# FFN output projection rewritten as blocked seven-product (Strassen-Winograd) rounds, with right operands precomputed into DRAM and streamed through a tile ring

A Trainium2 kernel in Tile, reviewed for correctness before it was run.

## The reference

~~~python
import math
import jax, jax.numpy as jnp
from jax import lax
import numpy as np
D_MODEL = 1024
BATCH = 1
SEQ = 1024
DEPTH = 1
CHUNK = 64
Q_BLOCK = 128
EPS = 1e-6
CONV_WIDTH = D_MODEL
CONV_KERNEL = 31
GLA_HEADS = 4
GLA_DK = D_MODEL // 2 // GLA_HEADS
GLA_DV = D_MODEL // GLA_HEADS
GLA_RANK = 16
GLA_GATE_NORM = 16.0
DIFF_HEADS = 8
DIFF_HD = D_MODEL // DIFF_HEADS // 2
DIFF_VD = 2 * DIFF_HD
FFN_HIDDEN = -(-8 * D_MODEL // (3 * 256)) * 256
IN_SPLITS = (
    CONV_WIDTH, CONV_WIDTH,
    GLA_HEADS * GLA_DK, GLA_HEADS * GLA_DK,
    GLA_HEADS * GLA_DV, GLA_HEADS * GLA_DV,
    GLA_RANK,
    DIFF_HEADS * 2 * DIFF_HD, DIFF_HEADS * 2 * DIFF_HD,
    DIFF_HEADS * DIFF_VD,
    D_MODEL, D_MODEL, D_MODEL,
)
IN_OFFSETS = tuple(sum(IN_SPLITS[:i + 1]) for i in range(len(IN_SPLITS) - 1))
IN_WIDTH = sum(IN_SPLITS)
kernel_name = 'hybrid_conv_gla_diffattn_streaming'
def rms_norm(x, g):
    xf = x.astype(jnp.float32)
    y = xf * lax.rsqrt(jnp.mean(xf * xf, axis=-1, keepdims=True) + EPS)
    return (y * g.astype(jnp.float32)).astype(x.dtype)
def layer_norm(x, g, b):
    xf = x.astype(jnp.float32)
    mu = jnp.mean(xf, axis=-1, keepdims=True)
    xc = xf - mu
    y = xc * lax.rsqrt(jnp.mean(xc * xc, axis=-1, keepdims=True) + EPS)
    return (y * g.astype(jnp.float32) + b.astype(jnp.float32)).astype(x.dtype)
def conv_module(a, gate, w_dw, ln_g, ln_b, w_pw):
    u = a * jax.nn.sigmoid(gate)
    rhs = w_dw[:, None, :].astype(u.dtype)
    u = lax.conv_general_dilated(
        u, rhs, window_strides=(1,), padding=[(CONV_KERNEL - 1, 0)],
        dimension_numbers=('NWC', 'WIO', 'NWC'), feature_group_count=CONV_WIDTH)
    u = jax.nn.silu(layer_norm(u, ln_g, ln_b))
    return u @ w_pw
def gla(q, k, v, og, f_low, w_f_up, b_f, norm_g):
    bsz, seq, _ = q.shape
    n = seq // CHUNK
    dt = v.dtype
    f32 = jnp.float32
    q = q.reshape(bsz, n, CHUNK, GLA_HEADS, GLA_DK).astype(f32) * (GLA_DK ** -0.5)
    k = k.reshape(bsz, n, CHUNK, GLA_HEADS, GLA_DK).astype(f32)
    v = v.reshape(bsz, n, CHUNK, GLA_HEADS, GLA_DV).astype(f32)
    logf = jax.nn.log_sigmoid((f_low @ w_f_up + b_f).astype(f32)) / GLA_GATE_NORM
    g = jnp.cumsum(logf.reshape(bsz, n, CHUNK, GLA_HEADS, GLA_DK), axis=2)
    g_last = g[:, :, -1:]
    q_g = q * jnp.exp(g)
    k_g = k * jnp.exp(-g)
    k_d = k * jnp.exp(g_last - g)
    causal = jnp.tril(jnp.ones((CHUNK, CHUNK), dtype=bool))
    att = jnp.einsum('bnihd,bnjhd->bnhij', q_g, k_g)
    att = jnp.where(causal, att, 0.0)
    o_intra = jnp.einsum('bnhij,bnjhv->bnihv', att, v)
    u = jnp.einsum('bnjhd,bnjhv->nbhdv', k_d, v)
    decay = jnp.exp(g_last[:, :, 0]).transpose(1, 0, 2, 3)
    def step(s, inp):
        dec, un = inp
        return dec[..., None] * s + un, s
    s0 = jnp.zeros((bsz, GLA_HEADS, GLA_DK, GLA_DV), f32)
    _, s_prev = lax.scan(step, s0, (decay, u))
    o_inter = jnp.einsum('bnihd,nbhdv->bnihv', q_g, s_prev)
    o = rms_norm(o_intra + o_inter, norm_g)
    o = o.reshape(bsz, seq, GLA_HEADS * GLA_DV).astype(dt)
    return o * jax.nn.silu(og)
def diff_attention(q, k, v, lq1, lk1, lq2, lk2, norm_g, lambda_init):
    bsz, seq, _ = q.shape
    f32 = jnp.float32
    q = q.reshape(bsz, seq, DIFF_HEADS, 2, DIFF_HD)
    k = k.reshape(bsz, seq, DIFF_HEADS, 2, DIFF_HD)
    v = v.reshape(bsz, seq, DIFF_HEADS, DIFF_VD)
    lam = (jnp.exp(jnp.sum(lq1.astype(f32) * lk1.astype(f32)))
           - jnp.exp(jnp.sum(lq2.astype(f32) * lk2.astype(f32))) + lambda_init)
    nqb = seq // Q_BLOCK
    qb = q.reshape(bsz, nqb, Q_BLOCK, DIFF_HEADS, 2, DIFF_HD).transpose(1, 0, 2, 3, 4, 5)
    key_chunk = jnp.arange(seq) // CHUNK
    scale = DIFF_HD ** -0.5
    def block(args):
        qi, idx = args
        s = jnp.einsum('bqhtd,bkhtd->bhtqk', qi, k, preferred_element_type=f32) * scale
        q_chunk = (idx * Q_BLOCK + jnp.arange(Q_BLOCK)) // CHUNK
        mask = key_chunk[None, :] <= q_chunk[:, None]
        s = jnp.where(mask, s, -jnp.inf)
        p = jax.nn.softmax(s, axis=-1)
        pd = p[:, :, 0] - lam * p[:, :, 1]
        return jnp.einsum('bhqk,bkhv->bqhv', pd.astype(v.dtype), v)
    o = lax.map(block, (qb, jnp.arange(nqb)))
    o = o.transpose(1, 0, 2, 3, 4).reshape(bsz, seq, DIFF_HEADS, DIFF_VD)
    o = rms_norm(o, norm_g) * (1.0 - lambda_init)
    return o.reshape(bsz, seq, DIFF_HEADS * DIFF_VD)
def setup_inputs(seed: int = 0) -> dict:
    key = jax.random.key(seed)
    ks = jax.random.split(key, 20)
    f32 = jnp.float32
    L, D = DEPTH, D_MODEL
    def nrm(k, shape, scale):
        return jax.random.normal(k, shape, f32) * scale
    return {
        'x': nrm(ks[0], (BATCH, SEQ, D), 1.0),
        'norm_mix_g': 1.0 + nrm(ks[1], (L, D), 0.02),
        'w_in': nrm(ks[2], (L, D, IN_WIDTH), D ** -0.5),
        'conv_dw': nrm(ks[3], (L, CONV_KERNEL, CONV_WIDTH), CONV_KERNEL ** -0.5),
        'conv_ln_g': 1.0 + nrm(ks[4], (L, CONV_WIDTH), 0.02),
        'conv_ln_b': nrm(ks[5], (L, CONV_WIDTH), 0.02),
        'w_conv_out': nrm(ks[6], (L, CONV_WIDTH, D), CONV_WIDTH ** -0.5),
        'gla_wf_up': nrm(ks[7], (L, GLA_RANK, GLA_HEADS * GLA_DK), GLA_RANK ** -0.5),
        'gla_bf': nrm(ks[8], (L, GLA_HEADS * GLA_DK), 0.1),
        'gla_norm_g': 1.0 + nrm(ks[9], (L, GLA_DV), 0.02),
        'diff_lq1': nrm(ks[10], (L, DIFF_HD), 0.1),
        'diff_lk1': nrm(ks[11], (L, DIFF_HD), 0.1),
        'diff_lq2': nrm(ks[12], (L, DIFF_HD), 0.1),
        'diff_lk2': nrm(ks[13], (L, DIFF_HD), 0.1),
        'diff_norm_g': 1.0 + nrm(ks[14], (L, DIFF_VD), 0.02),
        'w_out': nrm(ks[15], (L, D, D), D ** -0.5),
        'norm_ffn_g': 1.0 + nrm(ks[16], (L, D), 0.02),
        'w_ffn_in': nrm(ks[17], (L, D, 2 * FFN_HIDDEN), D ** -0.5),
        'w_ffn_out': nrm(ks[18], (L, FFN_HIDDEN, D), FFN_HIDDEN ** -0.5),
        'final_norm_g': 1.0 + nrm(ks[19], (D,), 0.02),
    }
def reference(x, norm_mix_g, w_in, conv_dw, conv_ln_g, conv_ln_b, w_conv_out,
              gla_wf_up, gla_bf, gla_norm_g, diff_lq1, diff_lk1, diff_lq2, diff_lk2,
              diff_norm_g, w_out, norm_ffn_g, w_ffn_in, w_ffn_out, final_norm_g):
    for l in range(DEPTH):
        lambda_init = 0.8 - 0.6 * math.exp(-0.3 * l)
        h = rms_norm(x, norm_mix_g[l])
        proj = h @ w_in[l]
        (c_val, c_gate, g_q, g_k, g_v, g_og, g_f, d_q, d_k, d_v,
         m_conv, m_gla, m_diff) = jnp.split(proj, IN_OFFSETS, axis=-1)
        o_conv = conv_module(c_val, c_gate, conv_dw[l], conv_ln_g[l], conv_ln_b[l], w_conv_out[l])
        o_gla = gla(g_q, g_k, g_v, g_og, g_f, gla_wf_up[l], gla_bf[l], gla_norm_g[l])
        o_diff = diff_attention(d_q, d_k, d_v, diff_lq1[l], diff_lk1[l], diff_lq2[l], diff_lk2[l],
                                diff_norm_g[l], lambda_init)
        y = (jax.nn.sigmoid(m_conv) * o_conv + jax.nn.sigmoid(m_gla) * o_gla
             + jax.nn.sigmoid(m_diff) * o_diff)
        x = x + y @ w_out[l]
        h = rms_norm(x, norm_ffn_g[l])
        gate, up = jnp.split(h @ w_ffn_in[l], 2, axis=-1)
        x = x + (jax.nn.silu(gate) * up) @ w_ffn_out[l]
    return rms_norm(x, final_norm_g)
_first_inputs = setup_inputs
def setup_inputs(seed=0):
    import zlib
    import numpy as np
    out = dict(_first_inputs(seed))
    spreads = {}
    factors = {'conv_ln_g': 7.844,
     'conv_ln_b': 8.0,
     'gla_bf': 4.405,
     'gla_norm_g': 8.0,
     'diff_lq1': 8.0,
     'diff_norm_g': 6.996,
     'norm_ffn_g': 4.408,
     'final_norm_g': 2.835}
    for name, (base, spread) in spreads.items():
        noise = np.random.default_rng([zlib.crc32(name.encode()), seed]).standard_normal(out[name].shape)
        drawn = base * np.exp(spread * noise) if base else spread * noise
        out[name] = __import__('jax').numpy.asarray(drawn.astype(out[name].dtype))
    for name, factor in factors.items():
        out[name] = (out[name] * factor).astype(out[name].dtype)
    return out
_narrow_inputs = setup_inputs
def setup_inputs(seed=0):
    out = dict(_narrow_inputs(seed))
    wider = {'conv_ln_g': 3.94,
     'conv_ln_b': 3.66,
     'gla_norm_g': 4.47,
     'diff_lq2': 4.25,
     'diff_norm_g': 3.89,
     'final_norm_g': 3.18}
    for name, times in wider.items():
        mean = out[name].mean()
        out[name] = (mean + times * (out[name] - mean)).astype(out[name].dtype)
    return out
_drawn_inputs = setup_inputs
def setup_inputs(seed=0):
    import zlib
    import numpy as np
    out = dict(_drawn_inputs(seed))
    spreads = {}
    factors = {}
    for name, (base, spread) in spreads.items():
        noise = np.random.default_rng([zlib.crc32(name.encode()), seed]).standard_normal(out[name].shape)
        drawn = base * np.exp(spread * noise) if base else spread * noise
        out[name] = __import__('jax').numpy.asarray(drawn.astype(out[name].dtype))
    for name, factor in factors.items():
        out[name] = (out[name] * factor).astype(out[name].dtype)
    return out
~~~

## The kernel before

This version passed the check below.

Parts that the change does not touch are left out, as marked.

~~~python
import heapq
from collections import deque
import concourse.bass as bass
import concourse.tile as tile
from concourse import mybir
F32 = mybir.dt.float32
F32R = mybir.dt.float32r
U8 = mybir.dt.uint8
AF = mybir.ActivationFunctionType
ALU = mybir.AluOpType
AX = mybir.AxisListType
PSUM = bass.MemoryType.PSUM
DRAM = bass.MemoryType.DRAM
P = 128
S = 1024
D = 1024
KT = D // P
NT = S // P
HALF = 512
TAPS = 31
NH = 4
DK = 128
DV = 256
ND = 8
FT = 22
EPS = 1e-6
NEG = -3.0e38
LAMBDA_INIT = 0.2
O_VAL, O_GATE = 0, 1024
O_GQ, O_GK, O_GV, O_OG, O_F = 2048, 2560, 3072, 4096, 5120
O_DQ = 5136
O_DK, O_DV = O_DQ + 1024, O_DQ + 2048
O_MC, O_MG, O_MD = O_DQ + 3072, O_DQ + 4096, O_DQ + 5120
P_DW, P_MIX, P_LNG, P_LNB, P_BF, P_GN, P_DN = 0, 248, 256, 264, 272, 276, 278
P_END = 279
def units():
# ... lines 37 to 47 left out
    out += [("WO", u) for u in range(4)]
    for j in range(FT // 2):
        out += [("FG", j), ("FU", j)]
    out += [("FO", j) for j in range(FT // 2)]
    return out
UNITS = units()
AHEAD = 7
MIX0, MIX1 = 2, 18
LAG = (3, 3, 3, 3, 4, 4, 4, 4)
SPACE = (2, 2, 2, 2, 2, 2, 3, 3)
TAP_RATE = {"head": 0.0, "blocks": 0.45, "gla": 0.45, "diff": 0.82}
def body(nc, tc, I, out):
    x_d, w_d, wf_d, wfup_d, par_d, lq_d, cst_d, msk_d, ffg_d, fng_d = I
    vec, act, pe, pool, sp = nc.vector, nc.scalar, nc.tensor, nc.gpsimd, nc.sync
    cpool = tc.alloc_tile_pool(name="cpool", bufs=1)
    big = tc.alloc_tile_pool(name="big", bufs=8)
    wp = tc.alloc_tile_pool(name="wp", bufs=2)
    dram = tc.alloc_tile_pool(name="dram", bufs=1, space=DRAM)
    ps = tc.alloc_tile_pool(name="ps", bufs=4, space=PSUM)
    yp = tc.alloc_tile_pool(name="yp", bufs=3)
    cv = tc.alloc_tile_pool(name="cv", bufs=1)
    tp = tc.alloc_tile_pool(name="tp", bufs=8)
    sx = tc.alloc_tile_pool(name="sx", bufs=1)
    y2 = lambda name: yp.tile([P, HALF], F32, tag="y2", name=name)
    s2 = lambda name: sp4.tile([P, HALF], F32, tag="s2", name=name, bufs=4)
    x2_ = lambda name: sx.tile([P, HALF], F32, tag="x2", name=name, bufs=12)
    cst = cpool.tile([P, 2 * P + 8], F32, name="cst")
    par = cpool.tile([P, P_END], F32, name="par")
    msk = cpool.tile([P, P], U8, name="msk")
    sm = cpool.tile([P, 32], F32, name="sm")
    ident = cst[:, 0:P]
    one = cst[:, 2 * P:2 * P + 1].broadcast_to([P, P])
    ones = cst[:, P:2 * P]
    mhalf = cpool.tile([P, 8], F32, name="mhalf")
    vec.memset(mhalf, -0.5)
    c_d = dram.tile([KT, P, S], F32, name="c_d")
    s_d = dram.tile([P, S], F32, name="s_d")
    yg_d = dram.tile([2, P, S], F32, name="yg_d")
    u_d = dram.tile([KT, P, S], F32, name="u_d")
    gt_d = dram.tile([KT, P, S], F32, name="gt_d")
    dg_d = dram.tile([ND, P, S], F32, name="dg_d")
    gg_d = dram.tile([2, P, S], F32, name="gg_d")
    x2_d = dram.tile([NT, P, D], F32, name="x2_d")
    m_d = dram.tile([FT, P, S], F32, name="m_d")
    y_d = dram.tile([KT, P, S], F32, name="y_d")
    g_d = dram.tile([KT, P, S], F32, name="g_d")
    def bank():
        return ps.tile([P, HALF], F32, tag="pb", name="pb", bufs=4)
    def bank2():
        return ps.tile([P, 2 * HALF], F32, tag="sc", name="sc", bufs=2)
    def f(ap):
        return ap.bitcast(F32)
    def stay(op):
        tc.keep_in_program_order(op)
    def hilo(hi, lo, src, pin=False):
        a = act.copy(hi, src)
        b = vec.tensor_tensor(out=lo, in0=src, in1=f(hi), op=ALU.subtract)
        if pin:
            stay(a)
            stay(b)
    def mm3(o, ah, al, bh, bl, start, stop, more=False):
        pe.matmul(o, ah, bh, start=start, stop=False, skip_group_check=more)
        pe.matmul(o, ah, bl, start=False, stop=False, skip_group_check=more)
        pe.matmul(o, al, bh, start=False, stop=stop, skip_group_check=more)
    def rstd(dst, ss, n, width):
        vec.tensor_scalar(out=dst, in0=ss, scalar1=1.0 / n, scalar2=EPS, op0=ALU.mult, op1=ALU.add)
        pool.tensor_tensor(out=dst, in0=dst, in1=mhalf[:, 0:width], op=ALU.pow)
    ready = deque()
    state = {"n": 0, "gen": None}
    def raw_half(i, hf):
        raw = wp.tile([P, 1024], F32, tag="wr", name="wr", bufs=2)
        sp.dma_start(raw, w_d[i, hf])
        return raw
    def like(ap, src):
        return ap if len(src.shape) == 2 else ap.rearrange("p (k n) -> p k n", k=src.shape[1])
    spare = deque()
    def wtiles():
        return [wp.tile([P, 2, HALF], F32R, tag=n, name=n, bufs=4) for n in ("wh", "wl")]
    def operand(src, pin=False):
        if not spare:
            th, tl = wtiles()
            spare.extend((th[:, i, :], tl[:, i, :]) for i in range(2))
        wh, wl = spare.popleft()
        hilo(like(wh, src), like(wl, src), src, pin)
        return wh, wl
    def wide(i, tiles):
        w = []
        ready.append(w)
        for hf in range(2):
            raws = [raw_half(i + a, hf) for a in range(2)]
            for q in range(2):
                th, tl = tiles()
                for a in range(2):
                    c = slice(a * 256, (a + 1) * 256)
                    hilo(th[:, :, c], tl[:, :, c], raws[a][:, q * HALF:(q + 1) * HALF].rearrange("p (k n) -> p k n", k=2))
                    yield
                w += [(th[:, j, :], tl[:, j, :]) for j in range(2)]
# ... lines 145 to 147 left out
    def pieces(i):
        w = []
        ready.append(w)
        for hf in range(2):
            raw = raws0[hf] if i == 0 else raw_half(i, hf)
            for q in range(2):
                w.append(operand(raw[:, q * HALF:(q + 1) * HALF], i == 0))
                yield
    def wfinish():
        if state["gen"] is not None:
            for _ in state["gen"]:
                pass
            state["gen"] = None
    late_w = deque()
    def late_tiles():
        if not late_w:
            th, tl = (big.tile([P, 4, HALF], F32R, tag="big", name=n) for n in ("oh", "ol"))
            late_w.extend([th[:, 2 * i:2 * i + 2, :], tl[:, 2 * i:2 * i + 2, :]] for i in range(2))
        return late_w.popleft()
    def wstart():
        n = state["n"]
        if n < len(UNITS) and UNITS[n][0] not in ("FG", "FU") and not MIX0 <= n < MIX1:
            if UNITS[n][0] == "WO":
                state["gen"] = wide(n, wtiles if UNITS[n][1] == 0 else late_tiles)
                state["n"] += 2
            else:
                state["gen"] = pieces(n)
                state["n"] += 1
    def wpiece():
        if state["gen"] is not None and next(state["gen"], 0) == 0:
            state["gen"] = None
    def unit():
        wfinish()
        if not ready:
            wstart()
            wfinish()
        w = ready.popleft()
        wstart()
        return w
    def wk(w, k, c=slice(0, 256)):
        return tuple(p[:, k % 2 * 256 + c.start:k % 2 * 256 + c.stop] for p in w[k // 2])
    events, clock = [], {"now": 0, "seq": 0, "conv": 0.0, "stage": "head"}
    def spawn(gen, after=0):
        clock["seq"] += 1
        heapq.heappush(events, (clock["now"] + after, clock["seq"], gen))
    def resume():
        due, _, gen = heapq.heappop(events)
        n = next(gen, None)
        if n is not None:
            clock["seq"] += 1
            heapq.heappush(events, (max(due, clock["now"]) + n, clock["seq"], gen))
    conv = {"ready": deque(), "next": deque(), "now": None, "n": 0}
    ups = [cv.tile([P, S + 32], F32, name=f"up{i}") for i in range(2)]
    def conv_load():
        while conv["ready"] and len(conv["next"]) + (conv["now"] is not None) < 2:
            ct = conv["ready"].popleft()
            up = ups[conv["n"] % 2]
            conv["n"] += 1
            sp.dma_start(up[:, TAPS - 1:TAPS - 1 + S], u_d[ct])
            conv["next"].append((ct, up))
    def conv_step():
        if conv["now"] is None:
            if not conv["next"]:
                return False
# ... lines 212 to 220 left out
    def tick():
# ... lines 222 to 225 left out
        while events and events[0][0] <= clock["now"]:
            resume()
    def run(gen):
        for _ in gen:
            tick()
    def drain():
        while events:
            clock["now"] = max(clock["now"], events[0][0])
            resume()
    def transposed(src, hh, hl, half, gcol, full=None):
        for k in range(KT):
            if half == 0 and k >= 4:
# ... lines 238 to 252 left out
    def bigset(pool_, tag, name):
        t = {(i, p): [pool_.tile([P, 4, HALF], F32R, tag=tag, name=f"{name}{p}{i}{j}") for j in range(2)]
             for i in range(2) for p in range(2)}
        return [[t[i, p] for i in range(2)] for p in range(2)]
    def hk(hset, half, k, c=slice(0, HALF)):
        return hset[0][half][k // 4][:, k % 4, c], hset[1][half][k // 4][:, k % 4, c]
    def proj_t(w, c, half, hset):
# ... lines 260 to 265 left out
    def proj_n(w, t, hset):
# ... lines 267 to 273 left out
        return o.rearrange("p (a b) -> p a b", a=2)
    def hs(half):
        return slice(half * HALF, (half + 1) * HALF)
    hset = bigset(big, "big", "h")
    T = {}
    def tblock(name):
        T[name] = [tp.tile([P, 4, HALF], F32R, tag="tp", name=f"{name}{p}") for p in range(2)]
    xs = [tp.tile([P, 2, D], F32, tag="tp", name="xt")[:, 0, :] for _ in range(NT)]
    junk = cv.tile([P, S], F32, tag="acc", name="junk", bufs=1)
# ... lines 283 to 342 left out
    lam = cpool.tile([P, 8], F32, name="lam")
# ... lines 344 to 358 left out
    def conv_taps(ct, up):
        acc = cv.tile([P, S], F32, tag="acc", name="acc", bufs=1)
# ... lines 361 to 394 left out
    q4 = lambda name: mix.tile([P, S], F32, tag="q4", name=name, bufs=12)
    e4 = lambda name: mix.tile([P, S], F32, tag="e4", name=name, bufs=2)
    h2 = lambda name, dt=F32R: mix.tile([P, HALF], dt, tag="h2", name=name, bufs=8)
    G, C = {}, {}
    def gla_begin():
# ... lines 400 to 404 left out
        wfx = mix.tile([P, KT, 96], F32R, tag="o4", name="wfx", bufs=2)
# ... lines 406 to 421 left out
    def decay(h):
# ... lines 423 to 437 left out
        dec = mix.tile([P, 16], F32, tag="dec", name="dec", bufs=2)
# ... lines 439 to 444 left out
    def gla_qk(h):
# ... lines 446 to 463 left out
        if h + 1 < NH:
            spawn(decay(h + 1), 2)
    def gla_kn(g, raw):
        pt = bank()
        for t in range(4):
# ... lines 469 to 473 left out
    def gla_v(h):
        w = unit()
        vh = mix.tile([P, NT, DV], F32R, tag="v8", name="vh", bufs=2)
        vl = mix.tile([P, NT, DV], F32R, tag="v8", name="vl", bufs=2)
# ... lines 478 to 507 left out
    def gla_core(h):
# ... lines 509 to 514 left out
        ss = mix.tile([P, 8], F32, tag="ss", name="ss", bufs=2)
        rs = mix.tile([P, 8], F32, tag="rs", name="rs", bufs=2)
        for grp in range(2):
# ... lines 518 to 520 left out
            o4 = mix.tile([P, 4, DV], F32, tag="o4", name="o4", bufs=2)
# ... lines 522 to 565 left out
    A = {}
    def diff_qk(h):
# ... lines 568 to 571 left out
        L, H = slice(0, 64), slice(64, 128)
# ... lines 573 to 593 left out
    def diff_v(j):
        w = unit()
        v = mix.tile([P, NT, 2 * P], F32, tag="v8", name="dv", bufs=2)
# ... lines 597 to 602 left out
    def diff_core(h):
        a = A[h]
        osb = mix.tile([P, NT, P], F32, tag="o4", name="osb", bufs=2)
        ss = mix.tile([P, 8], F32, tag="ss", name="ss", bufs=2)
        rs = mix.tile([P, 8], F32, tag="rs", name="rs", bufs=2)
        r0 = mix.tile([P, 8], F32, tag="r0", name="r0", bufs=2)
        def softmax(qb):
            n = (qb + 1) * P
            t = slice(qb * P, (qb + 1) * P)
            st_ = mix.tile([P, 8], F32, tag="st", name="st", bufs=4)
# ... lines 613 to 652 left out
        def values(qb, parts, st_):
# ... lines 654 to 659 left out
            jk = mix.tile([P, P], F32, tag="jk", name="jk", bufs=1)
            act.activation(jk, osb[:, qb, :], AF.Square, accum_out=ss[:, qb:qb + 1])
        pend, parts, plan = {}, {}, []
        def first(i):
            pend[i] = softmax(i)
        def second(i):
# ... lines 666 to 687 left out
        for half in range(2):
# ... lines 689 to 696 left out
            else:
                sp.dma_start(y_d[h][:, hs(half)], y)
            yield 1
        del A[h]
    def conv_gate(u):
        w = unit()
        for c in range(2):
            for half in range(2):
                if (u, c, half) == (3, 1, 1):
                    spawn(conv_split(0), 1)
                o = yield from proj_t(w, c, half, hset)
                sg = y2("sgc")
                sigmoid2(sg, o)
                sp.dma_start(g_d[2 * u + c, :, hs(half)], sg)
                yield
    PARTS = ((0, 1, 4, 5), (2, 3, 6, 7))
    def part(ap, i):
        return ap.rearrange("p (a q c) -> p a q c", a=2, q=2)[:, :, i, :]
    def pair(ap):
        return ap.rearrange("p (a c) -> p a c", a=2)
    def conv_norm(cs):
        csum = b4("csum")
        sp.dma_start(csum, s_d)
        for ct in range(KT):
            if ct % 2 == 0:
                c2 = keep.tile([P, 2, S], F32, tag="kb", name="c")
            sp.dma_start(c2[:, ct % 2, :], c_d[ct])
            cs.append(c2[:, ct % 2, :])
        yield 2
        mean = bank2()
        for half in range(2):
            pe.matmul(mean[:, hs(half)], ones, csum[:, hs(half)], start=True, stop=True)
        yield 2
        var = b4("var")
        for ct in range(KT):
            vec.tensor_tensor(out=cs[ct], in0=cs[ct], in1=mean, op=ALU.subtract)
            if ct == 0:
                act.activation(var, cs[ct], AF.Square)
            else:
                sq = b4("sq")
                act.activation(sq, cs[ct], AF.Square)
                vec.tensor_tensor(out=var, in0=var, in1=sq, op=ALU.add)
            yield 1 + ct % 2
        yield 2
        vs = bank()
        for t in range(NT):
            pe.matmul(vs[:, t:t + 1], var[:, t * P:(t + 1) * P], ones[:, 0:1], start=True, stop=True)
        rs = b4("rs")[:, 0:8]
        rstd(rs, vs[:, 0:8], 1, 8)
        yield 2
        rb = bank2()
        for t in range(NT):
            pe.matmul(rb[:, t * P:(t + 1) * P], rs[:, t:t + 1].broadcast_to([P, P]), ident, start=True, stop=True)
        yield 1
        for half in range(2):
            for ct in range(KT):
                c = part(cs[ct], half)
                vec.tensor_tensor(out=c, in0=c, in1=part(rb, half), op=ALU.mult)
                act.activation(c, c, AF.Silu, bias=par[:, P_LNB + ct:P_LNB + ct + 1],
                               scale=par[:, P_LNG + ct:P_LNG + ct + 1])
                if ct % 2:
                    yield 1
    uset = [[None, None], [None, None]]
    def conv_split(half):
        for p in range(2):
            uset[p][half] = [big.tile([P, 4, HALF], F32R, tag="big", name=f"u{p}{half}{j}") for j in range(2)]
        for ct in range(KT):
            uh, ul = hk(uset, half, ct)
            hilo(pair(uh), pair(ul), part(us[ct], half))
            if ct % 4 == 3:
                yield 1
    right = ("11", "T1", "T2", "21", "T3", "T4", "22")
    def lefts(alloc, a11, a21, a12, a22):
        s_ = {0: a11, 3: a12, 5: a22}
        p = None
        def comb(to, a, b, op):
            s_[to] = like(alloc("s"), a11)
            vec.tensor_tensor(out=s_[to], in0=a, in1=b, op=op)
        while True:
            p = yield operand(s_[p]) if p is not None else None
            if p == 1:
                comb(1, a21, a22, ALU.add)
            elif p == 2:
                comb(2, s_[1], a11, ALU.subtract)
            elif p == 4:
                comb(4, a11, a21, ALU.subtract)
            elif p == 6:
                comb(6, a12, s_[2], ALU.subtract)
    class Blocks:
        def __init__(self, order, makes, sums, blocks, finish, copy):
            self.order, self.makes, self.nxt = order, makes, 0
            self.sums, self.blocks, self.finish, self.copy = sums, blocks, finish, copy
            self.gens, self.made, self.chain = {}, {}, {}
        def make(self):
            if self.nxt < len(self.makes):
                n, p = self.makes[self.nxt]
                self.nxt += 1
                if n not in self.gens:
                    self.gens[n] = self.sums(n)
                    next(self.gens[n])
                self.made[n, p] = self.gens[n].send(p)
        def product(self, n, p):
            if p == 0:
                ab = bank2()
                self.chain[n] = {"a": ab[:, 0:HALF], "b": ab[:, HALF:]}
            ch = self.chain[n]
            if p == 3:
                ch["c"] = bank()
            o = ch["abacaab"[p]]
            wh, wl = self.made.pop((n, p))
            bh, bl = self.blocks[right[p]]
            fresh = p in (0, 1, 3)
            for k in range(4):
                kk = slice(k * P, (k + 1) * P)
                mm3(o, wh[:, kk], wl[:, kk], bh[:, k, :], bl[:, k, :], fresh and k == 0, k == 3, not fresh)
                if k % 2:
                    tick()
        def after(self, n, p):
            ch = self.chain[n]
            if p == 0:
                ch["p1"] = self.copy(ch["a"])
            elif p == 2:
                ch["u2"] = self.copy(ch["a"])
            elif p == 3:
                self.finish(n, 0, 0, ch["p1"], ch["c"])
            elif p == 4:
                ch["u3"] = self.copy(ch["a"])
                self.finish(n, 1, 1, ch["u3"], ch["b"])
            elif p == 5:
                self.finish(n, 1, 0, None, ch["a"])
            elif p == 6:
                self.finish(n, 0, 1, ch["u2"], ch["b"])
    xs2 = lambda name: sx.tile([P, HALF], F32, tag="s2", name=name, bufs=4)
    held = {}
    def mix_sums(n):
        raws = [raw_half(MIX0 + n, hf) for hf in range(2)]
        v = [r.rearrange("p (k c n) -> p c k n", k=4, c=2) for r in raws]
        return lefts(xs2, v[0][:, 0], v[0][:, 1], v[1][:, 0], v[1][:, 1])
    def mix_copy(src):
        c = x2_("c")
        act.copy(c, src)
        return c
    def mix_finish(n, i, j, add, src):
        kind, u = UNITS[MIX0 + n]
        t = x2_("t")
        if add is not None:
            vec.tensor_tensor(out=t, in0=src, in1=add, op=ALU.add)
            src = t
        if kind == "CV":
            if i == 1:
                sigmoid2(t, src)
                if j == 0:
                    conv_in(u, 0, t, held.pop("val"))
                else:
                    held["sg"] = t
            elif j == 0:
                held["val"] = t
            else:
                conv_in(u, 1, held.pop("sg"), t)
                conv_out(u)
        elif kind == "OG":
            act.activation(t, src, AF.Silu)
            if u < NH - 1:
                held[i, j] = t
            else:
                sp.dma_start(gt_d[2 * u + i][:, hs(j)], t)
        else:
            sigmoid2(t, src)
            if kind == "MG":
                g = held.pop((i, j))
                vec.scalar_tensor_tensor(out=t, in0=t, scalar=1.0, in1=g, op0=ALU.add, op1=ALU.mult)
            sp.dma_start((gt_d if kind == "MG" else dg_d)[2 * u + i][:, hs(j)], t)
    NM = MIX1 - MIX0
    order = [(0, 0), (0, 3), (0, 1), (0, 2), (0, 4)]
    for n in range(1, NM):
        order += [(n, 0), (n - 1, 5), (n - 1, 6)] + [(n, p) for p in range(1, 5)]
    order += [(NM - 1, 5), (NM - 1, 6)]
    mb = Blocks(order, order, mix_sums, T, mix_finish, mix_copy)
    w0 = unit()
    run(conv_half(0, w0, 0))
    w1 = unit()
    run(conv_half(1, w1, 0))
    run(conv_half(0, w0, 1))
    conv_out(0)
    for i, _ in enumerate(conv_half(1, w1, 1)):
        tick()
        if i % 2:
            mb.make()
    conv_out(1)
    for n, p in order:
        if (n, p) == (NM - 2, 0):
            C["wf"] = y2("wf")[:, 0:KT * 16].rearrange("p (k n) -> p k n", k=KT)
            C["wu3"] = y2("wu3")[0:96, :]
# ... lines 890 to 892 left out
        for _ in range(2):
            if len(mb.made) < AHEAD:
                mb.make()
        mb.product(n, p)
        if mb.nxt == len(order) and len(mb.made) < 4 and state["n"] == MIX0:
            state["n"] = MIX1
            wstart()
        mb.after(n, p)
    drain()
    sx.release()
    tp.release()
    mix = tc.alloc_tile_pool(name="mix", bufs=1)
    clock["stage"] = "gla"
    spawn(gla_begin(), 0)
    mixing = {"A": gla_qk, "V": gla_v, "MG": gla_mg, "CV": conv_unit,
              "QK": diff_qk, "DV": diff_v, "MC": conv_gate}
    late, us = {}, []
    for kind, i in UNITS[MIX1:]:
        if kind not in mixing:
            break
        if kind == "QK":
# ... lines 914 to 917 left out
        for _ in mixing[kind](i):
            tick()
            if kind == "MC" and not events and not late:
                mix.release()
                cv.release()
                sp4 = tc.alloc_tile_pool(name="sp4", bufs=4)
                keep = tc.alloc_tile_pool(name="keep", bufs=8)
                tail = tc.alloc_tile_pool(name="tail", bufs=8)
                b4 = lambda name: tail.tile([P, S], F32, tag="b4", name=name, bufs=9)
                late["tail"] = tail
                spawn(conv_norm(us))
    drain()
    spawn(conv_split(1))
    yset = bigset(keep, "kb", "y")
    def pointwise(u):
        w = unit()
        for half in range(2):
            for c in range(2):
                k = 2 * u + c
                sg, yb = s2("sg"), s2("yb")
                sp.dma_start(pair(sg), part(g_d[k], half))
                sp.dma_start(pair(yb), part(y_d[k], half))
                if k >= 6:
                    gg, yg = y2("gg"), y2("yg")
                    sp.dma_start(pair(gg), part(gg_d[k - 6], half))
                    sp.dma_start(pair(yg), part(yg_d[k - 6], half))
                    vec.scalar_tensor_tensor(out=gg, in0=gg, scalar=1.0, in1=yg, op0=ALU.add, op1=ALU.mult)
                    vec.tensor_tensor(out=yb, in0=yb, in1=gg, op=ALU.add)
                o = yield from proj_t(w, c, half, uset)
                vec.scalar_tensor_tensor(out=sg, in0=sg, scalar=1.0, in1=o, op0=ALU.add, op1=ALU.mult)
                vec.scalar_tensor_tensor(out=yb, in0=sg, scalar=0.5, in1=yb, op0=ALU.mult, op1=ALU.add)
                hilo(*hk(yset, half, k), yb)
                yield
    for u in range(4):
        run(pointwise(u))
    B = {}
    x2 = {}
    ffg = b4("ffg")
    sp.dma_start(ffg, ffg_d)
    def block(name, pool_, tag):
        B[name] = [pool_.tile([P, 4, HALF], F32R, tag=tag, name=f"b{name}{p}") for p in range(2)]
    def ffn_norm(t):
        xt = x2.pop(t)
        sp.dma_start(x2_d[t], xt)
        xn = b4("xn")
# ... lines 963 to 969 left out
        v4f = lambda a: a.bitcast(F32)
        def put(name, src):
            hilo(B[name][0][:, :, tt], B[name][1][:, :, tt], v4(src))
        pts = []
        for g in range(2):
            pt = bank()
            for k in range(4):
                pe.transpose(pt[:, k * P:(k + 1) * P], xn[:, (4 * g + k) * P:(4 * g + k + 1) * P], ident)
            pts.append(pt)
        old = lambda name, p: f(B[name][p][:, :, tt])
        if t < 4:
            put("11", pts[0])
# ... lines 982 to 984 left out
        u, v = b4("u"), b4("v")
        t1, t2_, r12, t3 = u[:, hs(0)], u[:, hs(1)], v[:, hs(0)], v[:, hs(1)]
        vec.tensor_tensor(out=v4(t1), in0=v4(pts[0]), in1=old("11", 0), op=ALU.subtract)
        vec.tensor_tensor(out=v4(t1), in0=v4(t1), in1=old("11", 1), op=ALU.subtract)
        act.copy(r12, pts[0])
        put("T1", t1)
        yield 2 if t in PARTS[0] else 0
        vec.tensor_tensor(out=t2_, in0=pts[1], in1=t1, op=ALU.subtract)
        put("T2", t2_)
        yield 2 if t in PARTS[0] else 0
        put("22", pts[1])
        vec.tensor_tensor(out=t3, in0=pts[1], in1=r12, op=ALU.subtract)
        put("T3", t3)
    def out_proj(half, c, w):
        for j, t in enumerate(PARTS[half]):
            if c == half:
                x2[t] = b4("x2")
                sp.dma_start(x2[t], x_d[t])
            tt = slice(j * P, (j + 1) * P)
            o = bank()
            for k in range(KT):
                mm3(o, *hk(yset, half, k, tt), *w[k], k == 0, k == KT - 1)
                if k in (2, 5):
                    yield
            xx = x2[t][:, hs(c)]
            vec.tensor_tensor(out=xx, in0=xx, in1=o, op=ALU.add)
            if c != half:
                spawn(ffn_norm(t), 0)
            yield
    wa = unit()
    run(out_proj(0, 0, wa))
    wb = unit()
    for name in ("11", "21"):
        block(name, big, "big")
    run(out_proj(0, 1, wb))
    for name in ("T2", "T3"):
        block(name, keep, "kb")
    run(out_proj(1, 1, wb))
    for name in ("22", "T1"):
        block(name, big, "big")
    run(out_proj(1, 0, wa))
    NU = FT
    first = state["n"]
    block("T4", keep, "kb")
    raw1 = keep.tile([P, 4, HALF], F32, tag="kb", name="raw1")
    for hf in range(2):
        sp.dma_start(raw1[:, 2 * hf:2 * hf + 2, :], w_d[first + 1, hf])
    def ffn_sums(n):
        if n == 1:
            return lefts(s2, *(raw1[:, i, :] for i in range(4)))
        r0, r1 = raw_half(first + n, 0), raw_half(first + n, 1)
        return lefts(s2, r0[:, 0:HALF], r0[:, HALF:], r1[:, 0:HALF], r1[:, HALF:])
    order = [(0, 0), (0, 3), (1, 0), (1, 3), (0, 1), (1, 1), (0, 2), (1, 2), (0, 4), (1, 4), (0, 6), (1, 6), (0, 5)]
    for n in range(1, NU):
        if n + 1 < NU:
            order.append((n + 1, 0))
        order += [(n, 5), (n, 6)] if n > 1 else [(n, 5)]
        if n + 1 < NU:
            order += [(n + 1, p) for p in range(1, 5)]
    makes = list(order)
    order[-8:] = [(NU - 2, 5), (NU - 1, 1), (NU - 1, 2), (NU - 2, 6), (NU - 1, 4), (NU - 1, 3), (NU - 1, 5), (NU - 1, 6)]
    sg = {}
    def finish(n, i, k, add=None, src=None):
        gate = n % 2 == 0
        key = (n // 2, i, k)
        if add is not None:
            t = (y2 if len(fbs) == 0 else m2 if gate else c2)("t")
            vec.tensor_tensor(out=t, in0=src, in1=add, op=ALU.add)
            src = t
        if gate:
            sg[key] = t if add is not None else m2("t")
            act.activation(sg[key], src, AF.Silu)
        else:
            t = sg.pop(key)
            vec.tensor_tensor(out=t, in0=src, in1=t, op=ALU.mult)
            sp.dma_start(m_d[2 * (n // 2) + i, :, hs(k)], t)
    def copy(src):
        c = (c2 if fbs else y2)("c")
        act.copy(c, src)
        return c
    fbs = []
    c2 = lambda name: fbs[0].tile([P, HALF], F32, tag="c2", name=name, bufs=6)
    m2 = lambda name: fbs[0].tile([P, HALF], F32, tag="m2", name=name, bufs=8)
    def t4_block():
        for k in range(4):
            u, v = c2("u"), c2("v")
            for o, p in ((u, 0), (v, 1)):
                vec.tensor_tensor(out=o, in0=f(B["21"][p][:, k, :]), in1=f(B["T2"][p][:, k, :]), op=ALU.subtract)
            vec.tensor_tensor(out=u, in0=u, in1=v, op=ALU.add)
            hilo(B["T4"][0][:, k, :], B["T4"][1][:, k, :], u)
            yield 3
    mids, x3 = {}, {}
    def load_mid(j):
        raw = keep.tile([P, 2, S], F32, tag="kb", name="mr")
        mh = big.tile([P, 2, S], F32R, tag="big", name="mh")
        ml = big.tile([P, 2, S], F32R, tag="big", name="ml")
        mids[j] = (mh, ml)
        for c in range(2):
            sp.dma_start(raw[:, c, :], m_d[2 * j + c])
        yield 2
        for c in range(2):
            for half in range(2):
                hilo(mh[:, c, hs(half)], ml[:, c, hs(half)], raw[:, c, hs(half)])
                yield 2
    def load_x3(*ts):
        for t in ts:
            x = keep.tile([P, 2, D], F32, tag="kb", name="x3")
            for i in range(2):
                sp.dma_start(x[:, i, :], x2_d[t + i])
                x3[t + i] = x[:, i, :]
    fb = Blocks(order, makes, ffn_sums, B, finish, copy)
    for _ in range(4):
        fb.make()
    for at, (n, p) in enumerate(order):
        if at == 4:
            drain()
            tail.release()
            fbs.append(tc.alloc_tile_pool(name="fb", bufs=1))
            spawn(t4_block(), 7)
        for _ in range(2 if at > 4 else 1):
            if len(fb.made) < (4 if at < 12 else AHEAD):
                fb.make()
        fb.product(n, p)
        if n == NU - 1:
            if p == 1:
                spawn(load_mid(0), 1)
                load_x3(0)
            elif p == 2:
                load_x3(2, 4)
            elif p == 4:
                load_x3(6)
        if fb.nxt == len(order) and len(fb.made) < 4 and state["n"] < first + NU:
            state["n"] = first + NU
            wstart()
        fb.after(n, p)
    drain()
    fbs[0].release()
    fc = tc.alloc_tile_pool(name="fc", bufs=1)
    fng = fc.tile([P, D], F32, tag="fng", name="fng")
    sp.dma_start(fng, fng_d)
    last = FT // 2 - 1
    def ffn_out(j):
        w = unit()
        mh, ml = mids.pop(j)
        if j < last:
            spawn(load_mid(j + 1), 1)
        for t in range(NT):
            tt = slice(t * P, (t + 1) * P)
            for half in range(2):
                o = bank()
                for c in range(2):
                    mm3(o, mh[:, c, tt], ml[:, c, tt], *w[2 * c + half], c == 0, c == 1)
                xx = x3[t][:, hs(half)]
                vec.tensor_tensor(out=xx, in0=xx, in1=o, op=ALU.add)
                yield
            if j == last:
                xn = fc.tile([P, D], F32, tag="xn", name="xn", bufs=3)
                ssc, rc = sm[:, t:t + 1], sm[:, 8 + t:9 + t]
                act.activation(xn, x3[t], AF.Square, accum_out=ssc)
                rstd(rc, ssc, D, 1)
                for c in (slice(0, D),) if t < NT - 1 else (hs(0), hs(1)):
                    vec.scalar_tensor_tensor(out=xn[:, c], in0=x3[t][:, c], scalar=rc, in1=fng[:, c],
                                             op0=ALU.mult, op1=ALU.mult)
                    sp.dma_start(out[t, :, c], xn[:, c])
    for j in range(FT // 2):
        run(ffn_out(j))
        drain()
    for p in (fc, keep, sp4, yp, ps, dram, wp, big, cpool):
        p.release()
def _arrays(inputs):
    import numpy as np
    a = {k: np.asarray(v) for k, v in inputs.items()}
    w_in, w_pw, w_out = a["w_in"][0], a["w_conv_out"][0], a["w_out"][0]
    w_fi, w_fo = a["w_ffn_in"][0], a["w_ffn_out"][0]
    def ktiles(w, cols):
        return np.concatenate([w[:, c:c + n].reshape(KT, P, n) for c, n in cols], axis=2).transpose(1, 0, 2)
    w = np.empty((len(UNITS), 2, P, 1024), np.float32)
    for i, (kind, j) in enumerate(UNITS):
        if kind == "FO":
            w[i] = w_fo[j * 256:(j + 1) * 256].reshape(2, P, 1024)
            continue
        pair = {"A": (O_GQ, O_GK), "CV": (O_VAL, O_GATE), "QK": (O_DQ, O_DK)}
        wide = {"V": O_GV, "OG": O_OG, "MG": O_MG, "DV": O_DV, "MD": O_MD, "MC": O_MC}
        if kind in pair:
            u = ktiles(w_in, [(o + j * P, P) for o in pair[kind]])
        elif kind in wide:
            u = ktiles(w_in, [(wide[kind] + j * 256, 256)])
        elif kind in ("FG", "FU"):
            u = ktiles(w_fi, [((kind == "FU") * FT * P + j * 256, 256)])
        else:
            u = ktiles(w_pw if kind == "PW" else w_out, [(j * 256, 256)])
# ... lines 1176 to 1186 left out
    arrays = {
        "x_dram": a["x"].reshape(NT, P, D),
        "w_dram": w,
        "wf_dram": w_in[:, O_F:O_F + 16].reshape(KT, P, 16).transpose(1, 0, 2),
# ... lines 1191 to 1197 left out
    }
    return {k: np.ascontiguousarray(v) for k, v in arrays.items()}
def _program(arrays):
    import concourse.bacc as bacc
    nc = bacc.Bacc("TRN2", target_bir_lowering=False, num_devices=1, dynamic_dma_scratch_size=1024)
    ins = [nc.dram_tensor(n, v.shape, mybir.dt.from_np(v.dtype), kind="ExternalInput").ap() for n, v in arrays.items()]
    out = nc.dram_tensor("out_0_dram", (NT, P, D), F32, kind="ExternalOutput").ap()
# ... lines 1205 to 1214 left out
~~~

## The change

The output projection of the FFN drops from eight block products to seven, using the same Winograd scheme as the mixing and FFN-in stages. `right_units` builds and hi/lo-splits the seven right operands of each hidden pair while FFN-in runs, and parks them in `wt_d`. A 14-tile ring then brings them back during sixteen rounds that accumulate into the residual tiles. From `n = 6` of FFN-in, and throughout the second stage, the C11 block is formed in PSUM by copying P1 into a bank and accumulating P2 on top. The final norm is split by column halves so that it can start as soon as each half is complete.

~~~diff
--- before.py
+++ after.py
@@ -87,9 +87,10 @@
     gt_d = dram.tile([KT, P, S], F32, name="gt_d")
     dg_d = dram.tile([ND, P, S], F32, name="dg_d")
     gg_d = dram.tile([2, P, S], F32, name="gg_d")
     x2_d = dram.tile([NT, P, D], F32, name="x2_d")
-    m_d = dram.tile([FT, P, S], F32, name="m_d")
+    m_d = dram.tile([FT // 2, 4, P, 4, P], F32, name="m_d")
+    wt_d = dram.tile([(7 * FT // 2 + 1) // 2, P, 4, HALF], F32, name="wt_d")
     y_d = dram.tile([KT, P, S], F32, name="y_d")
     g_d = dram.tile([KT, P, S], F32, name="g_d")
     def bank():
         return ps.tile([P, HALF], F32, tag="pb", name="pb", bufs=4)
@@ -118,9 +119,11 @@
         raw = wp.tile([P, 1024], F32, tag="wr", name="wr", bufs=2)
         sp.dma_start(raw, w_d[i, hf])
         return raw
     def like(ap, src):
-        return ap if len(src.shape) == 2 else ap.rearrange("p (k n) -> p k n", k=src.shape[1])
+        if len(src.shape) == 2:
+            return ap
+        return ap[:, 0:src.shape[1] * src.shape[2]].rearrange("p (k n) -> p k n", k=src.shape[1])
     spare = deque()
     def wtiles():
         return [wp.tile([P, 2, HALF], F32R, tag=n, name=n, bufs=4) for n in ("wh", "wl")]
     def operand(src, pin=False):
@@ -781,11 +784,14 @@
             elif p == 4:
                 comb(4, a11, a21, ALU.subtract)
             elif p == 6:
                 comb(6, a12, s_[2], ALU.subtract)
+    def of(blocks):
+        return lambda n, p: [tuple(b[:, k, :] for b in blocks[right[p]]) for k in range(4)]
     class Blocks:
-        def __init__(self, order, makes, sums, blocks, finish, copy):
+        def __init__(self, order, makes, sums, blocks, finish, copy, onto=None):
             self.order, self.makes, self.nxt = order, makes, 0
+            self.onto = len(makes) if onto is None else onto
             self.sums, self.blocks, self.finish, self.copy = sums, blocks, finish, copy
             self.gens, self.made, self.chain = {}, {}, {}
         def make(self):
             if self.nxt < len(self.makes):
@@ -799,27 +805,34 @@
             if p == 0:
                 ab = bank2()
                 self.chain[n] = {"a": ab[:, 0:HALF], "b": ab[:, HALF:]}
             ch = self.chain[n]
-            if p == 3:
+            if p == 3 and n < self.onto:
                 ch["c"] = bank()
             o = ch["abacaab"[p]]
             wh, wl = self.made.pop((n, p))
-            bh, bl = self.blocks[right[p]]
-            fresh = p in (0, 1, 3)
-            for k in range(4):
+            rhs = self.blocks(n, p)
+            fresh = p in (0, 1, 3)[:2 + (n < self.onto)]
+            for k, (bh, bl) in enumerate(rhs):
                 kk = slice(k * P, (k + 1) * P)
-                mm3(o, wh[:, kk], wl[:, kk], bh[:, k, :], bl[:, k, :], fresh and k == 0, k == 3, not fresh)
+                mm3(o, wh[:, kk], wl[:, kk], bh, bl, fresh and k == 0, k == len(rhs) - 1, not fresh)
                 if k % 2:
                     tick()
+        def first_copy(self, n):
+            ch = self.chain[n]
+            if n < self.onto:
+                ch["p1"] = self.copy(ch["a"])
+            else:
+                ch["c"] = bank()
+                act.copy(ch["c"], ch["a"])
         def after(self, n, p):
             ch = self.chain[n]
             if p == 0:
-                ch["p1"] = self.copy(ch["a"])
+                self.first_copy(n)
             elif p == 2:
                 ch["u2"] = self.copy(ch["a"])
             elif p == 3:
-                self.finish(n, 0, 0, ch["p1"], ch["c"])
+                self.finish(n, 0, 0, ch.get("p1"), ch["c"])
             elif p == 4:
                 ch["u3"] = self.copy(ch["a"])
                 self.finish(n, 1, 1, ch["u3"], ch["b"])
             elif p == 5:
@@ -870,9 +883,9 @@
     order = [(0, 0), (0, 3), (0, 1), (0, 2), (0, 4)]
     for n in range(1, NM):
         order += [(n, 0), (n - 1, 5), (n - 1, 6)] + [(n, p) for p in range(1, 5)]
     order += [(NM - 1, 5), (NM - 1, 6)]
-    mb = Blocks(order, order, mix_sums, T, mix_finish, mix_copy)
+    mb = Blocks(order, order, mix_sums, of(T), mix_finish, mix_copy)
     w0 = unit()
     run(conv_half(0, w0, 0))
     w1 = unit()
     run(conv_half(1, w1, 0))
@@ -1056,9 +1069,10 @@
             act.activation(sg[key], src, AF.Silu)
         else:
             t = sg.pop(key)
             vec.tensor_tensor(out=t, in0=src, in1=t, op=ALU.mult)
-            sp.dma_start(m_d[2 * (n // 2) + i, :, hs(k)], t)
+            sp.dma_start(m_d[n // 2][:, :, 2 * i + k, :].rearrange("t p c -> p t c"),
+                         t.rearrange("p (t c) -> p t c", t=4))
     def copy(src):
         c = (c2 if fbs else y2)("c")
         act.copy(c, src)
         return c
@@ -1072,28 +1086,97 @@
                 vec.tensor_tensor(out=o, in0=f(B["21"][p][:, k, :]), in1=f(B["T2"][p][:, k, :]), op=ALU.subtract)
             vec.tensor_tensor(out=u, in0=u, in1=v, op=ALU.add)
             hilo(B["T4"][0][:, k, :], B["T4"][1][:, k, :], u)
             yield 3
-    mids, x3 = {}, {}
-    def load_mid(j):
-        raw = keep.tile([P, 2, S], F32, tag="kb", name="mr")
-        mh = big.tile([P, 2, S], F32R, tag="big", name="mh")
-        ml = big.tile([P, 2, S], F32R, tag="big", name="ml")
-        mids[j] = (mh, ml)
-        for c in range(2):
-            sp.dma_start(raw[:, c, :], m_d[2 * j + c])
-        yield 2
-        for c in range(2):
-            for half in range(2):
-                hilo(mh[:, c, hs(half)], ml[:, c, hs(half)], raw[:, c, hs(half)])
+    PAIRS = FT // 2
+    NTL = (7 * PAIRS + 1) // 2
+    def right_units():
+        for j in range(PAIRS):
+            raw = keep.tile([P, 2, S], F32, tag="kb", name="wo")
+            for c in range(2):
+                sp.dma_start(raw[:, c, :], w_d[first + NU + j, c])
+            yield 4
+            b11, b12, b21, b22 = (raw[:, c, hs(half)] for c in range(2) for half in range(2))
+            ts = fbs[0].tile([P, HALF], F32, tag="ts", name="ts", bufs=1)
+            src = (b11, b12, b12, b21, ts, b12, b22)
+            for p in range(7):
+                if p == 1:
+                    vec.tensor_tensor(out=ts, in0=b22, in1=b12, op=ALU.subtract)
+                    vec.tensor_tensor(out=b12, in0=b12, in1=b11, op=ALU.subtract)
+                elif p == 2:
+                    vec.tensor_tensor(out=b12, in0=b22, in1=b12, op=ALU.subtract)
+                elif p == 5:
+                    vec.tensor_tensor(out=b12, in0=b21, in1=b12, op=ALU.subtract)
+                u = 7 * j + p
+                if u % 2 == 0:
+                    to = keep.tile([P, 4, HALF], F32R, tag="kb", name="to")
+                hilo(to[:, u % 2 * 2, :], to[:, u % 2 * 2 + 1, :], src[p])
+                if u % 2 or u == 7 * PAIRS - 1:
+                    n = u % 2 * 2 + 2
+                    sp.dma_start(wt_d[u // 2][:, 0:n, :], f(to[:, 0:n, :]))
                 yield 2
-    def load_x3(*ts):
-        for t in ts:
-            x = keep.tile([P, 2, D], F32, tag="kb", name="x3")
-            for i in range(2):
-                sp.dma_start(x[:, i, :], x2_d[t + i])
-                x3[t + i] = x[:, i, :]
-    fb = Blocks(order, makes, ffn_sums, B, finish, copy)
+        for i in range(2):
+            load_t(i)
+    RING = 14
+    tt, x3 = {}, {}
+    def load_t(i):
+        if i >= NTL:
+            return
+        at = i % RING
+        pool_, tag = (keep, "kb") if at in (0, 1, 6, 7) else (big, "big") if at < 12 else (fcs["fc"], "tt")
+        tt[i] = pool_.tile([P, 4, HALF], F32R, tag=tag, name="tt", bufs=8 if at < 12 else 2)
+        n = 2 if i == NTL - 1 and 7 * PAIRS % 2 else 4
+        sp.dma_start(f(tt[i][:, 0:n, :]), wt_d[i][:, 0:n, :])
+    def load_x3(t):
+        x = keep.tile([P, 2, D], F32, tag="kb", name="x3")
+        for i in range(2):
+            sp.dma_start(x[:, i, :], x2_d[t + 4 * i])
+            x3[t + 4 * i] = x[:, i, :]
+    ROUNDS = [(0, 0, 2), (1, 0, 2), (2, 0, 3), (3, 0, 3), (0, 2, 4), (1, 2, 5), (2, 3, 6), (3, 3, 6),
+              (0, 4, 7), (1, 5, 8), (2, 6, 9), (3, 6, 9), (0, 7, 11), (1, 8, 11), (2, 9, 11), (3, 9, 11)]
+    fcs = {}
+    def mid_sums(n):
+        t, j0, j1 = ROUNDS[n]
+        v = []
+        for i in range(2):
+            if i and n:
+                raw = fcs["fc"].tile([P, 1024], F32, tag="mr", name="mr", bufs=2)
+            else:
+                raw = wp.tile([P, 1024], F32, tag="wr", name="wr", bufs=2)
+            raw = raw[:, 0:(j1 - j0) * 2 * P].rearrange("p (j b c) -> p j b c", j=j1 - j0, b=2)
+            sp.dma_start(raw, m_d[j0:j1, t, :, 2 * i:2 * i + 2, :].rearrange("j p b c -> p j b c"))
+            v += [raw[:, :, b, :] for b in range(2)]
+        return lefts(s2, *v)
+    def unit_of(j, p):
+        u = 7 * j + p
+        return tuple(tt[u // 2][:, u % 2 * 2 + i, :] for i in range(2))
+    class Second(Blocks):
+        def after(self, n, p):
+            ch, (t, j0, j1) = self.chain[n], ROUNDS[n]
+            if p == 0:
+                self.first_copy(n)
+                return
+            i, j = ((1, 1), (0, 1), (0, 0), (1, 1), (1, 0), (0, 1))[p - 1]
+            x = x3[t + 4 * i][:, hs(j)]
+            vec.tensor_tensor(out=x, in0=x, in1=ch["bacaab"[p - 1]], op=ALU.add)
+            if j1 == PAIRS and p > 2:
+                final(t + 4 * i, j)
+    NR = len(ROUNDS)
+    order2 = [(0, p) for p in range(4)]
+    for n in range(NR - 1):
+        order2 += [(n + 1, 0), (n, 4), (n + 1, 1), (n + 1, 2), (n, 5), (n, 6), (n + 1, 3)]
+    order2 += [(NR - 1, p) for p in (4, 6, 5)]
+    makes2 = [(n, p) for n in range(NR) for p in range(7)]
+    last_use = {}
+    for at, (n, p) in enumerate(order2):
+        for j in range(*ROUNDS[n][1:]):
+            last_use[(7 * j + p) // 2] = at
+    loads = {}
+    for i, at in last_use.items():
+        loads.setdefault(at, []).append(i + RING)
+    f2 = Second(order2, makes2, mid_sums, lambda n, p: [unit_of(j, p) for j in range(*ROUNDS[n][1:])],
+                None, None, 0)
+    fb = Blocks(order, makes, ffn_sums, of(B), finish, copy, 6)
     for _ in range(4):
         fb.make()
     for at, (n, p) in enumerate(order):
         if at == 4:
@@ -1104,52 +1187,53 @@
         for _ in range(2 if at > 4 else 1):
             if len(fb.made) < (4 if at < 12 else AHEAD):
                 fb.make()
         fb.product(n, p)
+        if at == 14:
+            spawn(right_units(), 0)
         if n == NU - 1:
-            if p == 1:
-                spawn(load_mid(0), 1)
-                load_x3(0)
-            elif p == 2:
-                load_x3(2, 4)
-            elif p == 4:
-                load_x3(6)
-        if fb.nxt == len(order) and len(fb.made) < 4 and state["n"] < first + NU:
-            state["n"] = first + NU
-            wstart()
+            for i in {0: (2, 3), 1: (4, 5), 2: (6, 7), 3: (8, 9), 6: (10, 11)}.get(p, ()):
+                load_t(i)
+            for t in {4: (0, 1), 5: (2, 3)}.get(p, ()):
+                load_x3(t)
+        if fb.nxt == len(order) and f2.nxt < 7 and len(fb.made) + len(f2.made) < AHEAD:
+            f2.make()
         fb.after(n, p)
     drain()
     fbs[0].release()
     fc = tc.alloc_tile_pool(name="fc", bufs=1)
+    fcs["fc"] = fc
+    for i in (12, 13):
+        load_t(i)
     fng = fc.tile([P, D], F32, tag="fng", name="fng")
     sp.dma_start(fng, fng_d)
-    last = FT // 2 - 1
-    def ffn_out(j):
-        w = unit()
-        mh, ml = mids.pop(j)
-        if j < last:
-            spawn(load_mid(j + 1), 1)
-        for t in range(NT):
-            tt = slice(t * P, (t + 1) * P)
-            for half in range(2):
-                o = bank()
-                for c in range(2):
-                    mm3(o, mh[:, c, tt], ml[:, c, tt], *w[2 * c + half], c == 0, c == 1)
-                xx = x3[t][:, hs(half)]
-                vec.tensor_tensor(out=xx, in0=xx, in1=o, op=ALU.add)
-                yield
-            if j == last:
-                xn = fc.tile([P, D], F32, tag="xn", name="xn", bufs=3)
-                ssc, rc = sm[:, t:t + 1], sm[:, 8 + t:9 + t]
-                act.activation(xn, x3[t], AF.Square, accum_out=ssc)
-                rstd(rc, ssc, D, 1)
-                for c in (slice(0, D),) if t < NT - 1 else (hs(0), hs(1)):
-                    vec.scalar_tensor_tensor(out=xn[:, c], in0=x3[t][:, c], scalar=rc, in1=fng[:, c],
-                                             op0=ALU.mult, op1=ALU.mult)
-                    sp.dma_start(out[t, :, c], xn[:, c])
-    for j in range(FT // 2):
-        run(ffn_out(j))
-        drain()
+    norm = {}
+    def final(t, half):
+        if t not in norm:
+            norm[t] = fc.tile([P, D], F32, tag="xn", name="xn", bufs=2)
+            a, other = sm[:, t:t + 1], None
+        else:
+            a, other = sm[:, 8 + t:9 + t], sm[:, t:t + 1]
+        xn = norm[t]
+        act.activation(xn[:, hs(half)], x3[t][:, hs(half)], AF.Square, accum_out=a)
+        if other is None:
+            vec.tensor_scalar(out=a, in0=a, scalar1=D * EPS, scalar2=None, op0=ALU.add)
+            return
+        rc = sm[:, 16 + t:17 + t]
+        vec.tensor_scalar(out=rc, in0=a, scalar1=other, scalar2=1.0 / D, op0=ALU.add, op1=ALU.mult)
+        pool.tensor_tensor(out=rc, in0=rc, in1=mhalf[:, 0:1], op=ALU.pow)
+        for c in (hs(0), hs(1)):
+            vec.scalar_tensor_tensor(out=xn[:, c], in0=x3[t][:, c], scalar=rc, in1=fng[:, c], op0=ALU.mult, op1=ALU.mult)
+            sp.dma_start(out[t, :, c], xn[:, c])
+    for at, (n, p) in enumerate(order2):
+        for _ in range(2):
+            if len(f2.made) < AHEAD:
+                f2.make()
+        f2.product(n, p)
+        f2.after(n, p)
+        for i in loads.get(at, ()):
+            load_t(i)
+    drain()
     for p in (fc, keep, sp4, yp, ps, dram, wp, big, cpool):
         p.release()
 def _arrays(inputs):
     import numpy as np
~~~

## The check

The check is the build for the chip, then a run in the instruction-level simulator with its race detector on. The run must end, and the outputs must be finite and agree with the reference within bounds. The ways it can end:

A. it passes
B. a data race: two accesses to the same memory (SBUF, PSUM or DRAM) that nothing orders, a PSUM bank conflict among them
C. a semaphore race: a wait that different increments can meet, or an increment or clear that is not ordered with a wait and can change what the wait sees
D. deadlock or hang: instructions wait on each other for ever, whether the build finds the cycle, the simulator stops, or the run times out
E. NaN or inf turns up in an output or on the way
F. wrong values: finite, but they differ from the reference by more than the check allows
G. a read of memory that was never written or still holds another tile's data, or an access out of bounds
H. the build refuses the kernel: no space, an operand or instruction that the hardware rules do not allow, or a check of the builder such as low-precision accumulation
I. the chip stops the program with an error

## The review, before the run

**Accumulating onto a ScalarE-written bank (least trusted).** For `n >= onto`, `first_copy` does `act.copy(ch["c"], ch["a"])`. Product 3 then runs with no `start`, because `fresh` tests only `(0, 1)`.
- The Trainium skill's PSUM page says ScalarE writes leave the written bits alone. The add therefore happens only where an earlier matmul left the bits set.
- The fp32 transposes in `ffn_norm` leave `pb` banks with only their last 128 columns set. By the `drain()` at `at == 4` those transposes have ended.
- After it, `c` for n = 2, 3, 4, 5 is written by full 512-column matmuls with start. That is four consecutive tiles over four slots, so, counting only the tiles after that `drain()`, `onto = 6` is the first safe value if slots rotate.
- No partial start touches a `pb` bank afterwards, so `onto = 0` in the second stage inherits set bits. Only one `c` is live at a time.
- The remaining risk is a slot policy that does not rotate.

**Algebra.** In `right_units`, ts = B22-B12, then b12 becomes T1, T2 and B21-T2 in turn. These match `right` and the sign used by `t4_block`. In `Second.after`, C22 = P5+U3, C12 = U2+(P5+P3), C11 = P1+P2 and C21 = `a`. All are correct.

**Layouts.** `m_d[j][t][p][2i+k][c]` puts feature chunk `i` and token half `k` together. `mid_sums` yields a11, a21, a12, a22 in the argument order of `lefts`. Tokens `t` and `t+4` match `x3[t + 4 * i]`. The widest round has four pairs, 4·2·128 = 1024 columns, which fits `raw`. `ROUNDS` covers pairs 0..10 once for each t.

**Ring.** There are 77 units in 39 tiles.
- Positions are pos(n,0)=7n-3, (n,1)=7n-1, (n,2)=7n, (n,3)=7n+3, (n,4)=7n+5, (n,5)=7n+8 and (n,6)=7n+9, apart from the two ends.
- Tightest reloads: tile 35 is loaded at 76 and first used at 81; 36 at 80, used at 84; 37 at 85, used at 89; 38 at 86, used at 93. All others have more room.
- The half tile 38 is stored and loaded with only two rows.

**Slots.**
- `kb`: T2, T3 and T4 hold six of eight. `raw1` is fully read by `at` 11, so `wo` and `to` get two slots. Later it holds four ring tiles plus four `x3`.
- `big`: loads 2–5 and 8–11 follow the last uses of blocks 11, T1, 21 and 22.
- `fc`: 4+8+16+8 = 36 KB, equal to the old `tail` at 9·4 KB. The `fb` pool is 30 KB.
- `right_units` needs about 198 ticks; about 278 remain after `at == 14`.

**Operand slots.** `wh`/`wl` hold eight operands, while `makes2` differs from `order2`.
- Operand 12 is made at position 6 but, if slots rotate, needs the slot of operand 5, which is consumed at position 8.
- The products at positions 6, 7 and 8 need only earlier copies and operands. Operand 12 itself is first used at 15.
- The same holds for every parity, so there is no cycle. The join with the permuted FFN-in tail is also clear: if slots rotate, m154 waits for the product at 149, which is free to run.

**PSUM `sc`.** (n,5) and (n,6) precede (n+2,0), so two pairs suffice. `b` is read at p=1 before p=6 adds to it.

**DRAM and dtype.** `wt_d` and `m_d` are Tile tiles, so stores and loads are ordered by tracked dependencies. Hi/lo pairs travel as F32 through `f(...)`, so there is no casting DMA and the rounded bits survive. A builder rule about the producer of F32R operands is the one unknown here.

**Final norm.** `final` is called at p = 3, 6 for t and p = 4, 5 for t+4, each after that half's last add. The sum is (a + other + D·EPS)/D. Two `xn` tiles suffice, because the next round's p=3 comes after (n,5) and (n,6). `sm` indices reach 23 of 32.

**Uninitialised reads.** Short rounds write and read only `nj*128` columns, through the new `like`.

Chances: A 0.67, B 0.03, C 0.01, D 0.06, E 0.01, F 0.11, G 0.03, H 0.07, I 0.01.

Forecast: A

## The result

The version passed the check. It also gave the right result on a Trainium2 chip.

## Why

The check passed and the chip gave the right result. No earlier try and no run with a part left out is shown. The explanation below is therefore read from the code, and every variant named is marked not run.

**A copied seed under an accumulating product.** For `n >= self.onto`, `act.copy(ch["c"], ch["a"])` places P1 in a bank. Product 3 then adds to it, because `(0, 1, 3)[:2 + (n < self.onto)]` drops 3 from `fresh`.
- By the Trainium skill's page "PSUM — Partial Sum Buffer", a ScalarE write does not touch the written bits, so the add needs bits that a matmul set earlier.
- The transposes in `ffn_norm` can leave a `pb` bank with bits on its last 128 columns only. The last of them come before the `drain()` at `at == 4`, and so before every later bank.
- The `c` tiles of n = 2, 3, 4 and 5 are written by starting matmuls over all 512 columns. They are four tiles for four slots.
- From n = 6 nothing starts a matmul in a `pb` bank, so the bits stay set through the second stage.
- With `onto` at 2, a bank last used by transposes could lose P1 in 384 columns (not run).

**Operands made before they are fetched.** `right_units` yields 4 + 7·2 = 18 per pair, 198 in all.
- It is spawned after the product at position 14.
- The first ring load in the FFN-in loop comes after the product (21, 0), at position 145. Positions 15 to 145 give 131·2 = 262 ticks, so every `wt_d` store precedes that load in code order. This takes one tick as one unit of the clock; the body of `tick` is among the lines left out.
- Each load needs only the store of its own tile. Tiles 2 and 3 end with unit 7, stored about 22 ticks after the spawn; tiles 10 and 11, loaded after (21, 6), end with unit 23, stored about 62 ticks after it.
- A spawn some 115 products later, near position 130, would have put some of these loads ahead of their stores (not run).

**The ring.** `loads` issues tile i + 14 only after the last product that uses tile i.
- Tile 35 replaces tile 21. Tile 21 holds units 42 and 43, last used by (11, 1) at position 76. Tile 35 is first used by (12, 0) at position 81.
- Tracked tile releases keep the reload behind the matmuls that read the old tile.
- With reloads too late for the rounds, a product would look up `tt[u // 2]` before that tile is loaded, and the missing entry would stop the kernel while it is being built (not run).

**Space in `kb`.** T2, T3 and T4 hold six of eight slots, which leaves two for `wo` and `to`. A half-filled `to` crosses the pair boundary, and the next `wo` takes the slot of the finished one. Later, tiles 0, 1, 6 and 7 and four `x3` tiles fill the eight.

**Before `fc` exists.** `f2.nxt < 7` limits early makes to round 0, and `if i and n` gives that round only `wr` tiles. The `AHEAD` test gives the same bound: nothing leaves `f2.made` before the second stage, so seven early makes already fill it, and round 1, which needs `fcs["fc"]`, is not reached.

**Numbers.** `b12` becomes T1, then T2, then B21-T2 in place, each after its previous reader. `Second.after` reads `b` at p = 1 before p = 6 adds to it, and reads `a` at p = 2 and p = 4 before the next product extends it. The norm computes (a + other)/D, with `D * EPS` already inside `other`.

**Not settled.** No slot trace is shown. The right numbers fit `pb` slots that rotate, but they would also fit one slot being reused for every `c`, so they do not settle the policy. The pass does show that the builder accepts F32R operands loaded through `f(tt[i]...)`.

## On a chip

Here the chip also gave the right result. By the Trainium skill's PSUM page the chip does not guard the written-bit rules, and the bits persist from one kernel to the next. The code rests on its own starting matmuls for n = 2 to 5, and the slots they took are not shown.

## The review in hindsight

The forecast was right. The deciding step was the one on the bank that ScalarE writes: it counted the `c` tiles of n = 2 to 5 against four slots and concluded that "`onto = 6` is the first safe value if slots rotate". It also named rotation as the remaining risk, and the runs do not show that directly.

One count was coarse but not wrong. The review says "about 278 remain after `at == 14`", which counts to the end of the FFN-in order. The loads in that loop begin earlier, after (21, 0) at position 145, and a load traced before its store would read an unwritten part of `wt_d`. Each load needs only its own tile, and these loads reach no further than tile 11, about 62 ticks into `right_units`. Even all 198 ticks fit in the 262 before the first of them. The conclusion stands.

The doubt about the producer of F32R operands was left open and the pass closed it.

## What to carry to other kernels

A partial start, such as four transposes packed in one bank, can leave most bits clear, and on the chip the seed in those columns is then overwritten in silence. When a scratch tensor is filled by a spawned generator, check for each load that the store it reads comes earlier in code order, by counting the generator's steps up to that store; a total up to the end of the loop does not show this.
